# A change to a kernel

A Trainium2 kernel in raw Bass. Each change is traced through the code before it is run; then its result is given, and at the end why.

## The inputs

From the reference program:

~~~python
D_MODEL = 1024
BATCH = 1
SEQ = 256
DEPTH = 1
D_MIX = D_MODEL
D_POOL = D_MIX // 2
D_ATTN = D_MIX - D_POOL
POOL_WINDOWS = (2, 4, 8, 16)
N_POOL_GROUPS = len(POOL_WINDOWS)
POOL_GROUP_DIM = D_POOL // N_POOL_GROUPS
HEAD_DIM = 64
N_HEADS = D_ATTN // HEAD_DIM
DILATION_PAIRS = ((128, 1), (512, 4), (2048, 16))
Q_BLOCK = 128
D_PROJ_IN = D_POOL + 3 * D_ATTN
D_FF = 2816
N_MOD = 9
EPS = 1e-6
DEPTH_2 = 2
N_MIXERS = 2
N_HEADS_2 = D_MODEL // HEAD_DIM
MIX_WIDTH = N_HEADS_2 * HEAD_DIM
N_KV_A = max(1, N_HEADS_2 // 8)
N_KV_B = max(1, N_HEADS_2 // 4)
WINDOW = 128
MOBA_BLOCK = 256
MOBA_TOPK = 3
MOBA_Q_CHUNK = 16
ROPE_THETA = 10000.0
NORM_EPS = 1e-5
NEG = -1e30
N_LAYERS_A = (DEPTH_2 + 1) // 2
N_LAYERS_B = DEPTH_2 // 2
IN_A = 2 * MIX_WIDTH + 2 * N_KV_A * HEAD_DIM
IN_B = 2 * MIX_WIDTH + 2 * N_KV_B * HEAD_DIM
_drawn_inputs = setup_inputs
def setup_inputs(seed=0):
    out = dict(first_inputs(seed))
    for name, value in second_inputs(seed + 1).items():
        if name != "x":
            out[name + "_2"] = value
    return out
def setup_inputs(seed=0):
    import zlib
    import numpy as np
    out = dict(_drawn_inputs(seed))
    spreads = {}
    factors = {'b_ada': 2.69,
     'g_ffn1': 7.367,
     'g_mix': 4.872,
     'pool_scale': 5.284,
     'g_ffn2': 7.279,
     'norm_g_2': 8.0,
     'sinks_a_2': 5.317,
     'final_g_2': 2.943}
    for name, (base, spread) in spreads.items():
        noise = np.random.default_rng([zlib.crc32(name.encode()), seed]).standard_normal(out[name].shape)
        drawn = base * np.exp(spread * noise) if base else spread * noise
        out[name] = jnp.asarray(drawn.astype(out[name].dtype))
    for name, factor in factors.items():
        out[name] = (out[name] * factor).astype(out[name].dtype)
    return out
~~~

## The kernel

This version passes the check below. Parts that the changes do not touch are left out, as marked.

~~~python
from contextlib import ExitStack
import numpy as np
import concourse.bass as bass
from concourse import mybir
F32 = mybir.dt.float32
F32R = mybir.dt.float32r
ALU = mybir.AluOpType
ACT = mybir.ActivationFunctionType
AX_X = mybir.AxisListType.X
P = 128
S = 256
D = 1024
DC = D // P
F = 2816
UC = 256
UNIT = DC * UC
FB = F // UC
# ... lines 18 to 22 left out
MOD_UNITS = 9 * D // UC
MOD_START = 2 * D // UC
SW = 384
C_IDENT, C_ROT, C_DIST, C_MULT, C_WIN, C_CAUSAL = 0, 128, 256, 640, 1024, 1408
C_COS, C_SIN, C_COUNT, C_END = 1792, 2048, 2304, 2368
def shape_constants():
# ... lines 29 to 41 left out
    out[:, C_WIN:C_WIN + SW] = np.where((d >= 0) & (d < 128), 0.0, NEG)
    out[:, C_CAUSAL:C_CAUSAL + SW] = np.where(d >= 0, 0.0, NEG)
# ... lines 44 to 49 left out
        out[:, C_COUNT + 16 * g:C_COUNT + 16 * (g + 1)] = w / np.minimum(np.arange(16) + 1, w)
    return out
MIX_NORM = {"pool": 1, "window": 4, "causal": 5}
# ... lines 53 to 66 stand in the diff
            order += ["ROTK", "ROTQ", "Z0", "SC0"]
            for i in range(1, 4):
                order += [f"Q{i}", f"TPV{i - 1}", "ROTQ", f"Z{i}", f"SC{i}"]
            order += ["OUTA", "TPV3", "OUTB", "OUT1", "OUT2", "OUT3"]
        for what in order:
# ... lines 72 to 74 left out
            if kind in ("U", "K", "V", "KV", "Q", "Z", "W"):
                st.update(job=True, p=p, first=p == first_job)
# ... lines 77 to 89 left out
            elif kind in ("ROTK", "ROTQ"):
                st.update(r=r, p=p - 1 if kind == "ROTQ" else first_job)
                r += 1
            elif kind == "SC":
                st.update(h=h, local=h - first_head, rots=r, mods=mods, q=q)
# ... lines 95 to 101 stand in the diff
                y += 2
            elif kind in ("OUTA", "OUTB", "OUT"):
                st["u"] = u
                st["first_y"] = first_y
                if kind != "OUTA":
# ... lines 107 to 110 left out
        for st, after in zip(steps, steps[1:]):
            st["next"] = after
        if name == "pool":
            u += 3 * FB
        plans[name] = steps
# ... lines 116 to 126 stand in the diff
    return sum(n not in BY_ROWS for n in range(MOD_START, a + 1))
def slot_before(a):
    return max([n for n in range(MOD_START, a) if ADA_SLOT[n] == ADA_SLOT[a]], default=-1)
START_ORDER = (4, 0, 5, 1, 6, 2, 7, 3)
FFN_UNIT = (0, 3 * FB + 12)
FFN_NORM = (0, 2)
RESIDUAL = {1: 0, 2: 1, 3: 2, 5: 3}
def build(nc, x, c, w_ada, b_ada, g_ffn1, w1_gate, w1_up, w1_down, g_mix, w_in, w_pool, pool_scale, w_out,
          g_ffn2, w2_gate, w2_up, w2_down, g_final, norm_g_2, w_in_a_2, sinks_a_2, w_in_b_2, w_out_2,
          final_g_2, shape_consts, out):
    with ExitStack() as ctx:
        def sb(name, shape, dt=F32):
            return ctx.enter_context(nc.sbuf_tensor(name, shape, dt))
        def sem(name):
            return ctx.enter_context(nc.semaphore(name))
# ... lines 142 to 144 left out
        ada = sb("ada", [P, 2, DC, UC])
        macc = sb("macc", [P, 2, UC])
# ... lines 147 to 156 left out
        hhi = sb("hhi", [P, 2, S], F32R)
        hlo = sb("hlo", [P, 2, S], F32R)
        kraw = sb("kraw", [P, 2, S])
# ... lines 160 to 168 stand in the diff
        yhi = sb("yhi", [P, DC, S], F32R)
        ylo = sb("ylo", [P, DC, S], F32R)
        consts = sb("consts", [P, C_END])
        ones = sb("ones", [P, P])
        wpool = sb("wpool", [P, 4, P])
        biasT = sb("biasT", [P, 72])
        gainT = sb("gainT", [P, 60])
        cpad = sb("cpad", [P, DC, 32])
        mod = sb("mod", [P, 72])
# ... lines 178 to 192 left out
        acc = [ctx.enter_context(nc.psum_tensor(f"acc{i}", [P, 512], F32)) for i in range(4)]
        sc = [ctx.enter_context(nc.psum_tensor(f"sc{i}", [P, 512], F32)) for i in range(2)]
        tp0 = ctx.enter_context(nc.psum_tensor("tp0", [P, 512], F32))
        stat = ctx.enter_context(nc.psum_tensor("stat", [P, 512], F32))
        tp = [tp0, acc[2]]
        rot_ps = sc[0]
# ... lines 199 to 205 stand in the diff
        rope_c, rope_s = tn[:, 0:2], tn[:, 2:4]
# ... lines 207 to 212 stand in the diff
        rotation = consts[:, C_ROT:C_ROT + P]
        cos2 = cos_r.unsqueeze(1).to_broadcast([P, 2, S])
# ... lines 215 to 220 left out
        start_slots = [raw[:, n, :].rearrange("p (c n) -> p c n", c=DC) for n in (1, 2)] + [ada[:, 0], ada[:, 1]]
        ada_at = [ada[:, 0], ada[:, 1], xo[:, :, :].rearrange("p b n -> p (b n)").rearrange("p (c n) -> p c n", c=DC)]
        c_mul = cpad[:, :, 0:1].to_broadcast([P, DC, UC])
# ... lines 224 to 226 left out
        ffn_used = sem("ffn_used")
# ... lines 228 to 234 left out
        row_done = sem("row_done")
# ... lines 236 to 242 left out
        macc_done = sem("macc_done")
        mod_cols = sem("mod_cols")
        mod_done = sem("mod_done")
# ... lines 246 to 322 left out
        def _(sp):
            def load_unit(u, view, add=0, reps=None):
                if u >= NS or reps is not None:
                    sp.wait_ge(lo_done, u - NS + 1 + (3 * reps if reps is not None else 0))
                sp.dma_start(raw[:, u % NS, :].rearrange("p (c n) -> p c n", c=view.shape[1]),
                             view).then_inc(landed[u % NS], 16)
            def load_ada(a, reps=None):
# ... lines 330 to 336 stand in the diff
                    sp.wait_ge(x_t, DC)
                sp.dma_start(ada_at[ADA_SLOT[a]], w_ada_v[:, :, bass.ds(col, UC)]).then_inc(ada_in[ADA_SLOT[a]], 16)
            sp.dma_start(xo[:, :, :], x[0].rearrange("(b p) n -> p b n", p=P)).then_inc(x_in, 16)
            sp.dma_start(consts[:, 0:P], shape_consts[:, 0:P]).then_inc(consts_in, 16)
            sp.dma_start(rowsB[52:60, :], c.rearrange("a (k p) -> (a k) p", p=P)).then_inc(rows_in, 16)
            sp.dma_start(rowsB[0:8, :], g_ffn1.rearrange("a (k p) -> (a k) p", p=P)).then_inc(rows_in, 16)
            sp.dma_start(rowsA, b_ada.rearrange("a (k p) -> (a k) p", p=P)).then_inc(rows_in, 16)
            for n, a in enumerate(START_ORDER):
                if n == 7:
                    load_unit(0, ffn_w[0][0][:, :, 0:UC])
                if n >= 4:
                    sp.wait_ge(row_done, n - 3)
                sp.dma_start(start_slots[n % 4], w_ada_v[:, :, a * UC:(a + 1) * UC]).then_inc(ada0_in[n % 4], 16)
            sp.wait_ge(row_done, 5)
            load_unit(1, ffn_w[0][1][:, :, 0:UC])
            for f in range(2):
                base = FFN_UNIT[f]
                gate, up, down = ffn_w[f]
# ... lines 355 to 360 left out
                if first:
                    sp.wait_ge(row_done, 6)
                    load_unit(2, gate[:, :, UC:2 * UC])
                    load_unit(3, up[:, :, UC:2 * UC])
                    sp.wait_ge(row_done, MOD_START)
                    load_ada(8)
                    load_ada(9)
                    load_unit(4, down[:, 0:2, :])
                for start, end in ((1, 4), (4, FB - 1)) if first else ((0, 4), (4, FB - 1)):
                    with sp.Fori(start, end) as j:
                        u = base + 2
                        load_unit(u, gate[:, :, bass.ds(j * UC + UC, UC)], reps=j)
                        load_unit(u + 1, up[:, :, bass.ds(j * UC + UC, UC)], reps=j)
                        load_unit(u + 2, down[:, bass.ds(j * 2, 2), :], reps=j)
                        if first:
# ... lines 376 to 391 stand in the diff
                            continue
                        n = st["i"] if st["kind"] != "OUTB" else 0
                        if st["kind"] in ("OUTB", "OUT"):
                            load_unit(st["u"], out_w[name][:, :, n * UC:(n + 1) * UC])
                        else:
                            at = first_col[name][st["kind"]] + n * UC
                            load_unit(st["u"], in_w[name][:, :, at:at + UC])
                        for a in ada_after.get(st["u"], ()):
                            load_ada(a)
                if first:
                    sp.dma_start(fgain[:, :], final_g_2.rearrange("(a n) -> a n", a=1).to_broadcast([P, D])
                                 ).then_inc(late_in, 16)
                    sp.dma_start(sinks[:, :], sinks_a_2.to_broadcast([P, 16])).then_inc(late_in, 16)
            for j in range(4):
                sp.wait_ge(res_out, j + 1)
                sp.dma_start(out[0].rearrange("(b p) n -> p b n", p=P)[:, :, j * UC:(j + 1) * UC],
                             xo[:, :, j * UC:(j + 1) * UC]).then_inc(out_sent, 16)
            sp.wait_ge(out_sent, 64)
        @block.gpsimd
        def _(pool):
            steps = [0]
            def link(ins):
                steps[0] += 1
                ins.then_inc(pool_step, 1)
                pool.wait_ge(pool_step, steps[0])
            def product(a, reps=None):
                to = ada[:, ADA_SLOT[a]]
                pool.wait_ge(ada_in[ADA_SLOT[a]], ada_landings(a) + (16 * reps if reps is not None else 0))
                nc.gpsimd.tensor_tensor(to, to, c_mul, ALU.mult).then_inc(prod_done, 1)
            def add_squares(k):
                for m in range(1, 4):
# ... lines 423 to 426 left out
                    nc.gpsimd.tensor_tensor(std[:, :], first, sq[:, m], ALU.add).then_inc(sqs_done, 1)
            nc.gpsimd.memset(ones[:, :], 1.0).then_inc(set_done, 1)
            nc.gpsimd.memset(pw[:, :, :], 0.0).then_inc(set_done, 1)
            nc.gpsimd.memset(cpad[:, :, :], 0.0).then_inc(set_done, 1)
# ... lines 431 to 437 stand in the diff
                    pool.wait_ge(sm_read, h - 1)
                slope = 2.0 ** (-8.0 * (h + 1) / 8)
                link(nc.gpsimd.tensor_scalar(alibi[:, h % 2], consts[:, C_DIST:C_DIST + SW], -slope, None, ALU.mult))
                nc.gpsimd.tensor_tensor(alibi[:, h % 2], alibi[:, h % 2], consts[:, C_MULT:C_MULT + SW],
                                        ALU.add).then_inc(alibi_done, 1)
            def pooling(g):
                src = tmp[:, g]
                own = tmp[:, g, 8:8 + S]
                for i in range(g + 1):
                    to = pw[:, i % 2]
                    link(nc.gpsimd.tensor_tensor(to[:, 8:8 + S], src[:, 8:8 + S], src[:, 8 - 2 ** i:8 - 2 ** i + S],
# ... lines 449 to 461 left out
            pool.wait_ge(hlo_done, FB)
# ... lines 463 to 483 left out
        def _(act):
            def high(u, reps=None, by=None):
# ... lines 486 to 488 left out
                act.wait_ge(landed[u % NS], n + 16 * reps if reps is not None else n)
# ... lines 490 to 523 left out
            def job(st):
# ... lines 525 to 533 left out
                elif kind == "K":
                    to = kd[:, 2 * i:2 * i + 2] if mixer == "pool" else kraw[:, :, :]
# ... lines 536 to 575 left out
            def duplicate(st):
                act.wait_ge(rope_done, st["r"] + 1)
                for half in range(2):
                    for src in range(2):
                        if st["mixer"] == "window":
                            to, of = kd[64 * half:64 * half + 64, src], kraw[64 * src:64 * src + 64, 0]
                        else:
                            to, of = kd[64 * half:64 * half + 64, src::2], kraw[64 * src:64 * src + 64, :]
# ... lines 584 to 601 left out
            def probabilities(st, n):
                h = st["h"] + n
                act.wait_ge(tp_done, h + 1)
                nc.scalar.activation(probT[:, h % 2], tp[h % 2][:, 0:SW], ACT.Copy).then_inc(pt_done, 1)
# ... lines 606 to 663 left out
            def ffn(f):
                base, n0 = FFN_UNIT[f], FB * f
                done = (FB * 3 - 1) * f
                def silu(i, reps=None):
                    add = reps if reps is not None else 0
                    if n0 + i > 0:
                        act.wait_ge(hid_done, n0 + i + add)
                    nc.scalar.activation(silu_g, sc[0][:, :].rearrange("p (b n) -> p b n", b=2),
                                         ACT.Silu).then_inc(silu_done, 1)
                def hidden_high(i, reps=None, buf=0):
                    act.wait_ge(hid_done, n0 + i + 1 + (reps if reps is not None else 0))
                    nc.scalar.activation(hid_hi[buf][:, :, :], hidden, ACT.Copy).then_inc(hhi_done, 1)
                act.wait_ge(ffn_used, done + 1)
                silu(0)
                high(base + 3)
                act.wait_ge(ffn_used, done + 2)
# ... lines 680 to 682 left out
                with act.Fori(0, FB - 2) as j:
                    act.wait_ge(ffn_used, 3 * j + (done + 3))
                    silu(1, reps=j)
                    high(u + 3, reps=j)
                    act.wait_ge(ffn_used, 3 * j + (done + 4))
                    high(u + 4, reps=j)
                    act.wait_ge(ffn_used, 3 * j + (done + 5))
# ... lines 690 to 692 left out
                act.wait_ge(ffn_used, 3 * n + done + 3)
                silu(n + 1)
                high(u + 3 * n + 3)
                act.wait_ge(ffn_used, 3 * n + done + 4)
                hidden_high(n + 1, buf=1)
                high(u + 3 * n + 4)
                act.wait_ge(ffn_used, 3 * n + done + 5)
# ... lines 700 to 707 left out
            for at, g in ((8, g_mix), (16, g_ffn2), (32, norm_g_2), (48, pool_scale)):
                rows = g.rearrange("a (k p) -> (a k) p", p=P)
                act.dma_start(rowsB[at:at + rows.shape[0], :], rows).then_inc(rows_in, 16)
# ... lines 711 to 752 left out
        def _(dve):
            steps = [0]
            def link(ins):
                steps[0] += 1
                ins.then_inc(dve_step, 1)
                dve.wait_ge(dve_step, steps[0])
            def low(u, reps=None):
                if u >= UNITS:
                    return
                dve.wait_ge(hi_done, u + 1 + (3 * reps if reps is not None else 0))
                nc.vector.tensor_tensor(wlo[:, u % NS], raw[:, u % NS], whi[:, u % NS].bitcast(F32),
                                        ALU.subtract).then_inc(lo_done, 1)
            def residual(k, chunks=range(DC)):
                for m in chunks:
                    dve.wait_ge(delta, DC * RESIDUAL[k] + 2 * (m // 2) + 2)
                    bank = acc[m // 2] if k in (1, 3) else out_acc[RESIDUAL[k]][m // 2]
                    upd = bank[:, (m % 2) * S:(m % 2 + 1) * S]
                    if k == 5:
                        ins = nc.vector.tensor_tensor(hT[:, m], upd, hT[:, m], ALU.add)
                    else:
                        gate = mod[:, 40 + m:41 + m] if k == 2 else gate_h[:, k // 2, m:m + 1]
                        ins = nc.vector.scalar_tensor_tensor(out=hT[:, m], in0=upd, scalar=gate, in1=hT[:, m],
                                                             op0=ALU.mult, op1=ALU.add)
                    ins.then_inc(res_done, 1)
            def inverse_deviation(k):
                dve.wait_ge(std_done, k + 1)
# ... lines 779 to 784 stand in the diff
                            dve.wait_ge(nlo_done, DC * tnum[k] + m - 3)
                        nc.vector.scalar_tensor_tensor(out=tn[:, m % 4], in0=hT[:, m], scalar=norm_gain(k, m),
                                                       in1=rstd[:, :], op0=ALU.mult, op1=ALU.mult).then_inc(t_done, 1)
                    if m > 0:
                        n = m - 1
                        dve.wait_ge(nhi_done, DC * tnum[k] + n + 1)
                        nc.vector.scalar_tensor_tensor(out=nlo[:, n], in0=tn[:, n % 4], scalar=norm_shift(k, n),
                                                       in1=nhi[:, n].bitcast(F32), op0=ALU.add,
# ... lines 793 to 807 left out
            def plain_inverse():
                dve.wait_ge(plain_std, 1)
                link(nc.vector.reciprocal(rstd3, std[:, :]))
# ... lines 811 to 813 left out
                                                   in1=rstd3, op0=ALU.mult, op1=ALU.mult).then_inc(res_done, 1)
            def reduce_products(a, reps=None):
# ... lines 816 to 833 stand in the diff
                    out=coefA[:, k, lo:up], in0=mod[:, 24 * k + 8 + lo:24 * k + 8 + up], scalar=1.0,
                    in1=gainT[:, gain_col[k] + lo:gain_col[k] + up], op0=ALU.add, op1=ALU.mult)
            def copy_row(n):
                dve.wait_ge(row_done, n + 1)
                if n >= 2:
# ... lines 839 to 845 stand in the diff
                dve.wait_ge(mod_cols, 2 * i + 2)
                both = slice(2 * i, 2 * i + 2)
                nc.vector.tensor_tensor(mod[:, 0:16].rearrange("p (k n) -> p k n", k=2)[:, :, both],
                                        pair_ps[i][:, 0:4].rearrange("p (k n) -> p k n", k=2),
                                        biasT[:, 0:16].rearrange("p (k n) -> p k n", k=2)[:, :, both],
                                        ALU.add).then_inc(mod_done, 2)
                dve.wait_ge(mod_done, 2 * i + 2)
                link(coefficient(0, 2 * i, 2 * i + 2))
# ... lines 854 to 874 left out
            def rope(st):
# ... lines 876 to 879 left out
                if one:
                    src, ps = kraw[:, 0], rot_ps[:, 0:S]
                    a, b, to, co, si = rope_c[:, 0], rope_s[:, 0], kraw[:, 0], cos_r, sin_r
                else:
                    src = kraw[:, :, :] if st["kind"] == "ROTK" else qraw[:, :, :]
                    ps = rot_ps[:, :].rearrange("p (b n) -> p b n", b=2)
                    a, b, co, si = rope_c, rope_s, cos2, sin2
                    to = kraw[:, :, :] if st["kind"] == "ROTK" else qT[:, :, :]
# ... lines 888 to 891 left out
                nc.vector.tensor_tensor(to, a, b, ALU.add).then_inc(rope_done, 1)
            def masked_max(st, n):
# ... lines 894 to 899 left out
                else:
                    at = C_WIN if st["mixer"] == "window" else C_CAUSAL
# ... lines 902 to 941 left out
            def mixer(name):
                before, query = None, None
                for st in PLANS[name]:
# ... lines 945 to 983 left out
                    elif kind in ("OUTB", "OUT"):
# ... lines 985 to 989 left out
                        if st["i"] < 3 or name == "causal":
                            low(st["u"] + NS)
# ... lines 992 to 998 stand in the diff
                pair = acc[st["p"] % 2][:, :].rearrange("p (b n) -> p b n", b=2)
                nc.vector.tensor_tensor(pair, pair, rstd2, ALU.mult).then_inc(zr_done, 1)
            def gate(st):
                dve.wait_ge(job_out, st["p"] + 1)
                pair = acc[st["p"] % 2][:, :].rearrange("p (b n) -> p b n", b=2)
                nc.vector.scalar_tensor_tensor(out=sz[:, :, :], in0=sz[:, :, :], scalar=1.0, in1=pair, op0=ALU.add,
                                               op1=ALU.mult).then_inc(z_done, 1)
            def ffn(f):
                base, n0 = FFN_UNIT[f], FB * f
                done = (FB * 3 - 1) * f
                up_ps = sc[1][:, :].rearrange("p (b n) -> p b n", b=2)
                def hidden_product(i, reps=None):
                    add = reps if reps is not None else 0
                    dve.wait_ge(silu_done, n0 + i + 1 + add)
                    if n0 + i > 0:
                        dve.wait_ge(hlo_done, n0 + i + add)
                    nc.vector.tensor_tensor(hidden, silu_g, up_ps, ALU.mult).then_inc(hid_done, 1)
                def hidden_low(i, reps=None, buf=0):
                    dve.wait_ge(hhi_done, n0 + i + 1 + (reps if reps is not None else 0))
                    nc.vector.tensor_tensor(hid_lo[buf][:, :, :], hidden, hid_hi[buf][:, :, :].bitcast(F32),
                                            ALU.subtract).then_inc(hlo_done, 1)
                low(base + 3)
                dve.wait_ge(ffn_used, done + 2)
                hidden_product(0)
                low(base + 4)
                hidden_low(0)
# ... lines 1025 to 1031 stand in the diff
                        low(u + 3, reps=j)
                        dve.wait_ge(ffn_used, 3 * j + (done + 4))
                        hidden_product(1, reps=j)
                        low(u + 4, reps=j)
# ... lines 1036 to 1048 stand in the diff
                u = base + 2 + 3 * n
                low(u + 3)
                dve.wait_ge(ffn_used, 3 * n + done + 4)
                hidden_product(n + 1)
                hidden_low(n + 1, buf=1)
# ... lines 1054 to 1067 stand in the diff
                else:
                    for m in range(DC):
                        residual(3, (m,))
                        if m:
                            input_low(4, m - 1)
# ... lines 1073 to 1084 stand in the diff
            nc.vector.memset(tiny[:, 3:4], EPS1 * EPS2).then_inc(set_done, 1)
            dve.wait_ge(rows_t, 2)
            nc.vector.tensor_copy(biasT[:, :], sc[0][:, 0:72]).then_inc(gains_done, 1)
            nc.vector.tensor_copy(gainT[:, :], sc[0][:, 128:188]).then_inc(gains_done, 1)
            dve.wait_ge(c_done, 1)
            for m in range(DC):
                dve.wait_ge(x_t, 2 * (m // 2) + 2)
                nc.vector.tensor_copy(hT[:, m], acc[m // 2][:, (m % 2) * S:(m % 2 + 1) * S]).then_inc(res_done, 1)
# ... lines 1093 to 1103 left out
                pair_out(i)
                normalise_pair(i)
            low(1)
# ... lines 1107 to 1113 stand in the diff
            dve.wait_ge(mod_done, 32)
            link(coefficient(2))
            normalise(2)
            low(FFN_UNIT[1] + 2)
            ffn(1)
            low(FFN_UNIT[1] + 3 * FB + 2)
# ... lines 1120 to 1125 left out
            nc.vector.tensor_reduce(fst[:, 0], fss[:, :, :], AX_X, ALU.add).then_inc(fsum_done, 1)
# ... lines 1127 to 1135 left out
        def _(pe):
            mm = nc.tensor.matmul
# ... lines 1138 to 1141 left out
            def sum_squares(k, m, first, last=False):
                if m is None:
                    pe.wait_ge(sqs_done, 3 * k)
                else:
                    pe.wait_ge(sq_done, DC * k + m + 1)
                src = std[:, :] if m is None else sq[:, m % 4]
                mm(ss_ps, ones[:, :], src, start=first, stop=last).then_inc(ss_done, 1)
            def sums_within(k, n):
                if n == 6:
                    sum_squares(k, None, True)
                elif n == 7:
                    sum_squares(k, 4, False)
                    sum_squares(k, 5, False)
# ... lines 1155 to 1166 stand in the diff
                if n >= 2:
                    pe.wait_ge(macc_done, n - 1)
                for ch in range(DC):
                    part = slice(32 * (ch % 4), 32 * (ch % 4) + 32)
                    ins = mm(row_ps[n % 2][part, 0:UC], cpad[:, ch, :], start_slots[n % 4][:, ch, :], start=ch < 4,
                             stop=ch >= 4, skip_group_check=True)
                ins.then_inc(row_done, 1)
            def late_rows(a):
                pe.wait_ge(ada_in[ADA_SLOT[a]], ada_landings(a))
                pe.wait_ge(macc_done, a)
                for ch in range(DC):
                    part = slice(32 * (ch % 4), 32 * (ch % 4) + 32)
                    ins = mm(late_row_ps[part, 0:UC], cpad[:, ch, :], ada_at[ADA_SLOT[a]][:, ch, :], start=ch < 4,
                             stop=ch >= 4, skip_group_check=True)
                ins.then_inc(row_done, 1)
            def pair_sums(i):
                for at, n in ((2, 2 * i), (0, 2 * i + 1)):
                    pe.wait_ge(macc_done, n + 1)
# ... lines 1185 to 1187 left out
                    ins.then_inc(mod_cols, 1)
            def project(bank, slot, k=None, chunks=(0, 1), over=range(DC)):
                hi, lo = rows8(whi, slot), rows8(wlo, slot)
                order = [(m, ch) for m in chunks for ch in range(DC)]
                if k is not None:
                    order = [(m, ch) for ch in over for m in chunks]
                for m, ch in order:
                    if k is not None and m == 0:
                        pe.wait_ge(nlo_done, DC * tnum[k] + ch + 1)
                    at = slice(m * P, (m + 1) * P)
# ... lines 1198 to 1200 left out
            def project_rows(bank, slot, col, width, at0):
                hi, lo = rows8(whi, slot), rows8(wlo, slot)
                for b in range(2):
                    for ch in range(DC):
                        tok = slice(b * P, (b + 1) * P)
                        to = bank[:, at0 + b * width:at0 + (b + 1) * width]
# ... lines 1207 to 1212 left out
            def job(st):
# ... lines 1214 to 1238 left out
                if kind == "V":
                    ins = project_rows(bank, u % NS, 0, UC, 0)
# ... lines 1241 to 1245 left out
                    token_columns(MIX_NORM[st["mixer"]])
                    ins = project(bank, u % NS, chunks=(1,))
                elif kind == "Q" and st["next"]["kind"] == "TPV":
                    project(bank, u % NS, chunks=(0,))
                    if st["mixer"] == "pool":
                        pe.wait_ge(macc_done, 29)
                        pe.wait_ge(mod_done, 28)
                    transposes(st["next"], 0)
                    transposes(st["next"], 1)
                    ins = project(bank, u % NS, chunks=(1,))
                elif kind == "Z":
                    if st["mixer"] == "window" and st["i"] == 0:
                        pe.wait_ge(plain_sums, 1)
                        pe.wait_ge(rcol_done, 1)
                        mm(ss_ps, ones[:, :], plain_sq[0], start=True, stop=True).then_inc(plain_mm, 1)
# ... lines 1261 to 1274 left out
            def rotate(st):
# ... lines 1276 to 1280 left out
                if st["kind"] == "ROTK" and st["mixer"] == "window":
                    mm(rot_ps[:, 0:S], rotation, kraw[:, 0], start=True, stop=True).then_inc(rot_done, 1)
# ... lines 1283 to 1286 left out
            def scores(st, heads):
                if st["mixer"] == "pool":
                    pe.wait_ge(job_out, st["q"] + 1)
                    pe.wait_ge(mod_done, st["mods"])
# ... lines 1291 to 1310 left out
            def values(st, pair):
# ... lines 1312 to 1317 left out
                to = o_ps[pair]
                cols = [head_place(st["mixer"], st["local"] + 2 * pair + n)[2] for n in range(2)]
# ... lines 1320 to 1339 left out
            def out_product(st, j, m, chunks, first, last):
                hi, lo = rows8(whi, st["u"] % NS), rows8(wlo, st["u"] % NS)
                at = slice(m * P, (m + 1) * P)
                for ch in chunks:
                    if j == 0 and m == 0:
                        y_ready(st, ch)
                    to = out_acc[RESIDUAL[MIX_NORM[st["mixer"]] + 1]][j]
# ... lines 1347 to 1349 left out
            def out_rows(st, j, b, chunks, last):
                hi, lo = rows8(whi, st["u"] % NS), rows8(wlo, st["u"] % NS)
                tok = slice(b * P, (b + 1) * P)
                to = out_acc["last"][j][:, b * S:(b + 1) * S]
# ... lines 1354 to 1361 left out
            def residual_rows(j):
                for b in range(2):
                    for n in range(2):
                        at = b * S + n * P
                        mm(out_acc["last"][j][:, at:at + P], hT[:, 2 * j + n, b * P:(b + 1) * P], ident,
                           start=(b == 0 and n == 0), stop=False, skip_group_check=True)
            def out_step(st, before):
# ... lines 1369 to 1371 left out
                early, late = range(0, 6), range(6, 8)
                if kind in ("OUTA", "OUT"):
                    pe.wait_ge(lo_done, st["u"] + 1)
                    pe.wait_ge(job_out, st["jobs"] - (kind == "OUTA"))
# ... lines 1376 to 1402 left out
                if kind == "OUTB":
                    out_product(st, 0, 0, late, False, True).then_inc(delta, 1)
                    out_product(st, 0, 1, late, False, True).then_inc(delta, 1)
# ... lines 1406 to 1412 left out
            def mixer(name):
                before = None
                for st in PLANS[name]:
# ... lines 1416 to 1421 left out
                    elif kind == "SC":
                        if st["next"]["kind"] == "OUTA" and name == "pool":
# ... lines 1424 to 1428 left out
                    elif kind in ("OUTA", "OUTB", "OUT"):
                        out_step(st, before)
                    elif kind == "ROW":
                        late_rows(st["i"])
                    elif kind == "MOD":
                        ps = mod3_ps
                        if st["i"] == 30:
                            pe.wait_ge(sm_read, st["h"])
                            ps = mod2_ps
                        pe.wait_ge(mod_done, st["i"])
                        mod_sum(st["i"], ps[:, 0:2])
                        mod_sum(st["i"] + 1, ps[:, 2:4])
                    before = st
            def ffn(f):
                base, n0, k = FFN_UNIT[f], FB * f, FFN_NORM[f]
                def gate(u, i, reps=None, norm=None):
                    add = reps if reps is not None else 0
                    pe.wait_ge(lo_done, u + 1 + 3 * add)
                    if n0 + i > 0:
                        pe.wait_ge(silu_done, n0 + i + add)
                    if norm == 0:
                        project(sc[0], u % NS, norm, over=range(0, 2))
                        pair_sums(3)
                    project(sc[0], u % NS, norm, over=range(2 if norm == 0 else 0, DC)).then_inc(ffn_used, 1)
                def up(u, i, reps=None):
                    add = reps if reps is not None else 0
                    pe.wait_ge(lo_done, u + 1 + 3 * add)
                    if n0 + i > 0:
                        pe.wait_ge(hid_done, n0 + i + add)
                    project(sc[1], u % NS).then_inc(ffn_used, 1)
                def down(u, i, reps=None, buf=0):
                    add = reps if reps is not None else 0
                    hi, lo = rows2(whi, u % NS), rows2(wlo, u % NS)
                    first = reps is None and i == 0
                    pe.wait_ge(lo_done, u + 1 + 3 * add)
                    pe.wait_ge(hlo_done, n0 + i + 1 + add)
                    for m in range(DC):
                        for n in range(2):
                            at = slice(m * P, (m + 1) * P)
                            ins = split_product(acc[m // 2][:, (m % 2) * S:(m % 2 + 1) * S], hi[:, n, at], lo[:, n, at],
                                                hid_hi[buf][:, n], hid_lo[buf][:, n],
                                                first and m % 2 == 0 and n == 0, False)
                        yield m, ins
                gate(base, 0, norm=k)
# ... lines 1473 to 1518 stand in the diff
            nc.tensor.transpose(sc[0][:, 128:188], rowsB, ident[0:60, 0:60]).then_inc(rows_t, 1)
            pe.wait_ge(x_in, 16)
            for m in range(DC):
                for b in range(2):
                    at = (m % 2) * S + b * P
                    ins = nc.tensor.transpose(acc[m // 2][:, at:at + P], xo[:, b, m * P:(m + 1) * P], ident)
# ... lines 1525 to 1529 left out
            for m in range(DC):
                sum_squares(0, m, m == 0, m == DC - 1)
# ... lines 1532 to 1534 left out
                ada_rows(2 * i + 1)
                if i < 3:
                    pair_sums(i)
            ffn(0)
            pe.wait_ge(tables_in, 16)
            mixer("pool")
            sums_after(2)
            ffn(1)
            mixer("window")
            mixer("causal")
tnum = {0: 0, 1: 1, 2: 2, 4: 3, 5: 4}
z_pairs = {"window": 4, "causal": 12}
def y_chunk(st, n):
# ... lines 1548 to 1551 left out
        for st in PLANS[name]:
# ... lines 1553 to 1575 left out
~~~

## The check

Each version is built for the chip and then run in the instruction-level simulator with its race detector on. The run must end, and the outputs must be finite and agree with the reference within bounds. A version can fail by a data race, a semaphore race, a deadlock, NaN or inf, wrong values, a read of memory that it has not written, or a refusal by the build. The simulator fills memory that was never written with NaN and refuses most reads of bytes that still belong to an earlier tile.

## Change 1, to the kernel above

~~~diff
--- before.py
+++ after.py
@@ -53,14 +53,15 @@
 STAT = {4: 3, 5: 4}
 def mixer_plan():
     u, p, r, h, g, y, z = 3 * FB, 0, 0, 0, 0, 0, 0
-    mods = MOD_START
+    mods = 20
     plans = {}
     for name in ("pool", "window", "causal"):
         steps = []
         first_job, first_head, first_pair, first_y, first_rot = p, h, g, y, r
         if name == "pool":
-            order = ["U0", "ROW23", "U1", "MOD22", "ROW24", "K0", "ROW25", "K1", "MOD24", "ROW26", "V0", "ROW27", "Q0",
-                     "MOD26", "ROW28", "W0", "W1", "V1", "SC0", "Q1", "TPV0", "SC1", "OUTA", "TPV1", "OUTB", "ROW29",
+            order = ["U0", "ROW20", "U1", "ROW21", "K0", "MOD20", "ROW22", "K1", "ROW23", "V0", "MOD22", "ROW24",
+                     "Q0", "ROW25", "W0", "MOD24", "ROW26", "W1", "ROW27", "V1", "SC0", "Q1", "TPV0", "SC1", "OUTA",
+                     "TPV1", "OUTB", "MOD26", "ROW28", "ROW29",
                      "OUT1", "MOD28", "ROW30", "OUT2", "ROW31", "OUT3", "MOD30"]
         else:
             order = ["KV0", "Q0"] if name == "window" else ["K0", "V0", "Q0"]
@@ -95,7 +96,6 @@
                 h += 4
             elif kind == "MOD":
                 st["h"] = h
-                mods = 22
             elif kind == "TPV":
                 st.update(h=first_head + 4 * i, g=g, y=y, local=4 * i)
                 g += 2
@@ -116,11 +116,11 @@
     assert u == 3 * FB + 12 + 3 * FB + 13 + 14
     return plans, u
 PLANS, UNITS = mixer_plan()
-BY_ROWS = range(20, 32)
-ADA_SLOT = {a: 1 if 9 <= a < 20 else a % 2 for a in range(MOD_START, MOD_UNITS)}
-ADA_SLOT.update({a: (0, 2, 1)[(a - 20) % 3] for a in BY_ROWS})
+BY_ROWS = range(19, 32)
+ADA_SLOT = {a: 1 if 9 <= a < 19 else a % 2 for a in range(MOD_START, MOD_UNITS)}
+ADA_SLOT.update({a: (0, 2, 1)[(a - 19) % 3] for a in BY_ROWS})
 def macc_slot(a):
-    return a % 2 if a in BY_ROWS else ADA_SLOT[a]
+    return a - 10 if 10 <= a < 19 else a - 34 if a >= 34 else None
 def ada_landings(a):
     return 16 * sum(ADA_SLOT[n] == ADA_SLOT[a] for n in range(MOD_START, a + 1))
 def products(a):
@@ -160,9 +160,8 @@
         kd = sb("kd", [P, 4, S])
         qraw = sb("qraw", [P, 2, S])
         qT = sb("qT", [P, 2, S])
-        vv = sb("vv", [P, 2, 512])
+        vp = sb("vp", [P, 10, UC])
         sz = sb("sz", [P, 2, S])
-        prob = sb("prob", [P, 4, SW])
         probT = sb("probT", [P, 2, SW])
         alibi = sb("alibi", [P, 2, SW])
         og = sb("og", [P, 2, S])
@@ -199,7 +198,7 @@
         out_acc = {1: [acc[0], acc[1]] * 2, 3: [acc[1], acc[0]] * 2, "last": [acc[1], acc[0], acc[2], acc[3]]}
         o_ps = [acc[3], stat]
         ss_ps = stat[:, 0:S]
-        mod1_ps, mod2_ps, mod3_ps = stat[:, S:S + 4], sc[0][:, 0:4], acc[3][:, 0:4]
+        mod1_ps, mod2_ps, mod3_ps = stat[:, S:S + 16], sc[0][:, 0:8], acc[3][:, 0:4]
         row_ps = acc[0:2]
         late_row_ps = tp0
         pair_ps = [tp0, acc[2], acc[3], sc[1]]
@@ -207,6 +206,9 @@
         cos_r, sin_r, rstd3 = sq[:, 0], sq[:, 1], sq[:, 2]
         rcol_ps = stat[:, S + 8:S + 10]
         plain_sq = [tmp[:, m, 0:S] for m in range(4)] + [pw[:, m, 0:S] for m in range(2)] + [og[:, m] for m in range(2)]
+        vv = vp[:, 0:4, :].rearrange("p (b k) n -> p b (k n)", b=2)
+        prob = vp[:, 4:10, :].rearrange("p k n -> p (k n)").rearrange("p (s n) -> p s n", s=4)
+        sums_at = vp[:, :, :].rearrange("p k n -> p (k n)")
         rowsA = kd[0:72, 0, 0:P]
         rowsB = kd[0:60, 1, 0:P]
         ident = consts[:, C_IDENT:C_IDENT + P]
@@ -330,7 +332,7 @@
                 col = a * UC if reps is None else reps * UC + a * UC
                 last = slot_before(a)
                 if last in BY_ROWS:
-                    sp.wait_ge(row_done, MOD_START + last - 20 + 1)
+                    sp.wait_ge(row_done, MOD_START + last - 19 + 1)
                 elif last >= 0:
                     sp.wait_ge(macc_done, last + 1 + (reps if reps is not None else 0))
                 elif ADA_SLOT[a] == 2:
@@ -376,16 +378,17 @@
                             load_ada(10, reps=j - 1)
                     if end == 4 and first:
                         sp.dma_start(consts[:, P:C_END], shape_consts[:, P:C_END]).then_inc(tables_in, 16)
+                        load_ada(19)
                         load_ada(20)
-                        load_ada(21)
                     elif end == 4:
                         load_ada(34)
                         load_ada(35)
                 load_unit(base + 32, down[:, 2 * (FB - 1):2 * FB, :])
                 if first:
                     sp.dma_start(wpool[:, :, :], w_pool[0].rearrange("g c d -> c g d")).then_inc(wpool_in, 16)
-                    ada_after = {3 * FB: (19,), 3 * FB + 2: (22,), 3 * FB + 3: (23,), 3 * FB + 4: (24, 25), 3 * FB + 5: (26,),
-                                 3 * FB + 6: (27,), 3 * FB + 7: (28,), 3 * FB + 10: (29,), 3 * FB + 11: (30, 31)}
+                    ada_after = {3 * FB: (21,), 3 * FB + 2: (22,), 3 * FB + 3: (23,), 3 * FB + 4: (24,), 3 * FB + 5: (25,),
+                                 3 * FB + 6: (26,), 3 * FB + 7: (27,), 3 * FB + 8: (28,), 3 * FB + 9: (29,),
+                                 3 * FB + 10: (30,), 3 * FB + 11: (31,)}
                 for name in ("pool",) if first else ("window", "causal"):
                     for st in PLANS[name]:
                         if "u" not in st or st["kind"] == "OUTA":
@@ -431,7 +434,7 @@
             pool.wait_ge(c_done, 1)
             product(8)
             product(9)
-            with pool.Fori(0, FB - 1) as j:
+            with pool.Fori(0, FB - 2) as j:
                 product(10, reps=j)
             def bias(h):
                 if h >= 2:
@@ -779,6 +782,10 @@
                 link(nc.vector.reciprocal(rstd[:, :], std[:, :]))
             def normalise(k):
                 inverse_deviation(k)
+                if k == 1:
+                    mod_out(16, mod2_ps, 4)
+                    dve.wait_ge(mod_done, 20)
+                    link(coefficient(1))
                 for m in range(DC + 1):
                     if m < DC:
                         if m >= 4:
@@ -816,18 +823,17 @@
                 add = reps if reps is not None else 0
                 dve.wait_ge(prod_done, products(a) + add)
                 slot = macc_slot(a)
-                last = max([n for n in range(a) if (n % 2 if n < MOD_START else macc_slot(n)) == slot], default=-1)
-                if last >= 0:
-                    dve.wait_ge(mod_cols, last + 1 + add)
-                nc.vector.tensor_reduce(macc[:, slot], ada[:, slot].rearrange("p c n -> p n c"), AX_X,
+                if slot is None:
+                    dve.wait_ge(mod_cols, a - 1)
+                    to = macc[:, a % 2]
+                else:
+                    to = sums_at[:, slot * UC:(slot + 1) * UC] if reps is None else sums_at[:, bass.ds(reps * UC + slot * UC, UC)]
+                nc.vector.tensor_reduce(to, ada[:, ADA_SLOT[a]].rearrange("p c n -> p n c"), AX_X,
                                         ALU.add).then_inc(macc_done, 1)
-            def mod_out(a, count=2, reps=None):
-                n = 2 * count
-                dve.wait_ge(mod_cols, a + count + (reps if reps is not None else 0))
-                late = reps is None and 19 <= a
-                ps = (mod3_ps if late and 22 <= a < 30 else mod2_ps if late and a < 32 else mod1_ps)[:, 0:n]
-                at = 2 * a if reps is None else reps * 2 + 2 * a
-                nc.vector.tensor_tensor(mod[:, bass.ds(at, n)], ps, biasT[:, bass.ds(at, n)],
+            def mod_out(a, ps, count=2):
+                dve.wait_ge(mod_cols, a + count)
+                cols = slice(2 * a, 2 * (a + count))
+                nc.vector.tensor_tensor(mod[:, cols], ps[:, 0:2 * count], biasT[:, cols],
                                         ALU.add).then_inc(mod_done, count)
             def coefficient(k, lo=0, up=8):
                 return nc.vector.scalar_tensor_tensor(
@@ -839,7 +845,7 @@
                     dve.wait_ge(mod_cols, n - 1)
                 nc.vector.tensor_copy(macc[:, n % 2], row_ps[n % 2][:, 0:UC]).then_inc(macc_done, 1)
             def copy_late_row(a):
-                dve.wait_ge(row_done, MOD_START + a - 20 + 1)
+                dve.wait_ge(row_done, MOD_START + a - 19 + 1)
                 dve.wait_ge(mod_cols, a - 1)
                 nc.vector.tensor_copy(macc[:, a % 2], late_row_ps[:, 0:UC]).then_inc(macc_done, 1)
             def pair_out(i):
@@ -992,7 +998,7 @@
                     elif kind == "ROW":
                         copy_late_row(st["i"])
                     elif kind == "MOD":
-                        mod_out(st["i"])
+                        mod_out(st["i"], mod2_ps if st["i"] == 30 else mod3_ps)
                     before = st
             def scale_z(st):
                 dve.wait_ge(job_done, st["p"] + 1)
@@ -1025,7 +1031,6 @@
                 if f == 0:
                     reduce_products(8)
                     reduce_products(9)
-                    mod_out(8, 1)
                 for start, end in ((0, FB - 2),) if f == 0 else ((0, 2), (2, 6), (6, FB - 2)):
                     with dve.Fori(start, end) as j:
                         u = base + 2
@@ -1036,13 +1041,11 @@
                         hidden_low(1, reps=j)
                         low(u + 5, reps=j)
                         if f == 0:
-                            mod_out(9, 1, reps=j)
                             reduce_products(10, reps=j)
                     if end == 2:
                         reduce_products(32)
                         reduce_products(33)
                     elif end == 6:
-                        mod_out(32)
                         reduce_products(34)
                         reduce_products(35)
                 n = FB - 2
@@ -1054,14 +1057,13 @@
                 low(u + 4)
                 if f == 0:
                     low(u + 5)
-                    mod_out(9 + n, 1)
-                    reduce_products(10 + n)
                 if f == 1:
-                    mod_out(34)
+                    mod_out(32, mod1_ps, 4)
                     dve.wait_ge(mod_done, MOD_UNITS)
                     link(nc.vector.tensor_scalar(gate_h[:, 1], mod[:, 64:72], 0.5, None, ALU.mult))
                 else:
-                    dve.wait_ge(mod_done, 19)
+                    mod_out(8, mod1_ps, 8)
+                    dve.wait_ge(mod_done, 16)
                     link(nc.vector.tensor_scalar(gate_h[:, 0], mod[:, 16:24], 0.5, None, ALU.mult))
                 if f == 0:
                     residual(1)
@@ -1073,12 +1075,7 @@
                     input_low(4, DC - 1)
                     low(u + 5)
                 if f == 0:
-                    copy_late_row(20)
-                    copy_late_row(21)
-                    mod_out(19, 1)
-                    dve.wait_ge(mod_done, 20)
-                    link(coefficient(1))
-                    mod_out(20)
+                    copy_late_row(19)
             nc.vector.memset(tiny[:, 0:1], EPS1)
             nc.vector.memset(tiny[:, 1:2], EPS2)
             nc.vector.memset(tiny[:, 2:3], 0.0)
@@ -1107,7 +1104,6 @@
             low(2)
             ffn(0)
             normalise(1)
-            copy_late_row(22)
             low(FFN_UNIT[0] + 3 * FB + 2)
             dve.wait_ge(tables_in, 16)
             mixer("pool")
@@ -1155,12 +1151,12 @@
             def sums_after(k):
                 sum_squares(k, 6, False)
                 sum_squares(k, 7, False, True)
-            def mod_sum(a, to, reps=None):
-                pe.wait_ge(macc_done, a + 1 + (reps if reps is not None else 0))
+            def mod_sum(a, to):
+                pe.wait_ge(macc_done, a + 1)
                 slot = macc_slot(a)
+                sums = macc[:, a % 2] if slot is None else vp[:, slot]
                 for n in range(2):
-                    ins = mm(to[:, n:n + 1], macc[:, slot, n * P:(n + 1) * P], ones[:, 0:1],
-                             start=True, stop=True)
+                    ins = mm(to[:, n:n + 1], sums[:, n * P:(n + 1) * P], ones[:, 0:1], start=True, stop=True)
                 ins.then_inc(mod_cols, 1)
             def ada_rows(n):
                 pe.wait_ge(ada0_in[n % 4], 16 * (n // 4 + 1))
@@ -1473,46 +1469,29 @@
                 up(base + 1, 0)
                 gate(base + 2, 1)
                 up(base + 3, 1)
-                if f == 0:
-                    mod_sum(8, mod1_ps[:, 0:2])
                 for m, ins in down(base + 4, 0):
                     if m == DC - 1:
                         ins.then_inc(ffn_used, 1)
-                if f == 0:
-                    pe.wait_ge(mod_done, 9)
-                    mod_sum(9, mod1_ps[:, 0:2])
-                for start, end in ((1, FB - 1),) if f == 0 else ((1, 3), (3, FB - 1)):
-                    with pe.Fori(start, end) as j:
-                        gate(base + 2, 1, reps=j)
-                        up(base + 3, 1, reps=j)
-                        for m, ins in down(base + 4, 0, reps=j):
-                            if m == DC - 1:
-                                ins.then_inc(ffn_used, 1)
-                        if f == 0:
-                            pe.wait_ge(mod_done, 9 + j)
-                            mod_sum(9, mod1_ps[:, 0:2], reps=j)
-                    if end == 3:
-                        mod_sum(32, mod1_ps[:, 0:2])
-                        mod_sum(33, mod1_ps[:, 2:4])
-                if f == 1:
-                    pe.wait_ge(mod_done, 34)
-                    mod_sum(34, mod1_ps[:, 0:2])
-                    mod_sum(35, mod1_ps[:, 2:4])
+                with pe.Fori(1, FB - 1) as j:
+                    gate(base + 2, 1, reps=j)
+                    up(base + 3, 1, reps=j)
+                    for m, ins in down(base + 4, 0, reps=j):
+                        if m == DC - 1:
+                            ins.then_inc(ffn_used, 1)
+                first_unit, count = (8, 8) if f == 0 else (32, 4)
+                for n in range(count):
+                    mod_sum(first_unit + n, mod1_ps[:, 2 * n:2 * n + 2])
                 for m, ins in down(base + 32, FB - 1, buf=1):
                     ins.then_inc(delta, 1)
-                    if f == 0 and m == 5:
-                        mod_sum(19, mod2_ps[:, 0:2])
-                    if f == 0:
-                        sums_within(1, m)
                 if f == 0:
-                    late_rows(20)
-                    late_rows(21)
-                if f == 0:
+                    pe.wait_ge(mod_done, 16)
+                    sum_squares(1, None, True)
+                    sum_squares(1, 4, False)
+                    sum_squares(1, 5, False)
+                    late_rows(19)
                     sums_after(1)
-                    pe.wait_ge(mod_done, 20)
-                    mod_sum(20, mod2_ps[:, 0:2])
-                    mod_sum(21, mod2_ps[:, 2:4])
-                    late_rows(22)
+                    for n in range(4):
+                        mod_sum(16 + n, mod2_ps[:, 2 * n:2 * n + 2])
             pe.wait_ge(consts_in, 16)
             pe.wait_ge(rows_in, 128)
             nc.tensor.transpose(sc[0][:, 0:72], rowsA, ident[0:72, 0:72]).then_inc(rows_t, 1)
~~~

### Trace

1. The hunks, in order.
 - Plan: `mods = 20`. The pool order now carries ROW20 to ROW31 and MOD20 to MOD30, and `mods = 22` is gone.
 - `BY_ROWS` becomes 19..31. `ADA_SLOT` shifts, and `macc_slot` gives 0..8 for units 10..18, 0 and 1 for 34 and 35, else None.
 - SBUF: `vv` and `prob` become views of `vp` [P,10,256], with `sums_at` a flat view.
 - PSUM: `mod1_ps` grows to 16 columns of `stat`, `mod2_ps` to 8 columns of `sc[0]`.
 - SP: the `row_done` base is 19, `load_ada(19)` and `load_ada(20)` come early, and `ada_after` is re-spaced.
 - Pool engine: the product loop has one trip fewer.
 - DVE: `normalise(1)` takes units 16..19. `reduce_products` writes `vp`. `mod_out` takes a bank and a count. The late copies in `ffn` shrink to 19, and `copy_late_row(22)` goes.
 - PE: `mod_sum` reads `macc` or `vp`. The sums leave the FFN loop, and the end of `ffn(0)` is rewritten.

2. Space and views. `vv` held 1024 floats and `prob` 1536. `vp` holds 2560, so there is no growth. `vp[:, 4:10]` is 1536 = 4×384. Slot 8 ends at float 2304, inside the tensor.

3. Loop counts, FB = 11. The Pool loop runs j = 0..8, giving units 10..18. SP calls `load_ada(10, reps=j - 1)` for j = 1..9, the same nine units. DVE's `Fori(0, FB - 2)` reduces the same nine, at `reps*UC`: trip 0 writes floats 0..255, trip 4 writes 1024..1279, trip 8 writes 2048..2303. `products(10)` = 3, so the trips wait for `prod_done` 3..11, and two products plus nine give 11. These counts agree.

4. Do the sums outlive reuse of `ada[:,1]` and `vp`? `load_ada(10, reps)` waits `macc_done` 10 + reps, the reduce of the preceding unit. `mod_sum(a)` waits `macc_done` a+1 and precedes the pool mixer's jobs on PE, whose results gate later writes of `vv` and `prob`. For 34 and 35, the earlier readers of `vv` on PE finish before the FFN results that DVE has waited on. Closed on the printed lines.

5. Bank `stat` in `ffn(0)`. PE puts units 8..15 in columns 256..271. DVE runs `mod_out(8, mod1_ps, 8)` after `mod_cols` 16, giving `mod_done` 16. PE then has `pe.wait_ge(mod_done, 16)` before `sum_squares(1, None, True)`. The Trainium skill says two engines on one bank and quadrant at once is an error, and that a starting matmul clears bits over the whole bank. The wait orders the read, and each matmul of a mod sum is finished by itself. Closed.

6. End of `ffn(0)`. `late_rows(19)` waits `macc_done` 19, reached by unit 18's reduce. `row_done` becomes 9. `copy_late_row(19)` waits `row_done` 8+0+1 = 9 and `mod_cols` 18. PE goes on to `mod_sum(16)` and `mod_sum(17)`, giving `mod_cols` 18, so the copy proceeds and `macc_done` = 20. `mod_sum(19)` then passes, `mod_cols` = 20, and `normalise(1)` runs its `mod_out(16, mod2_ps, 4)`. `inverse_deviation(1)` needs only `sums_after(1)`, which PE issues earlier. `sc[0]` was read by silu before the last `down`, through `hlo_done`. No cycle here.

7. Adaptive loads. Unit 21 has slot 1, last 18, wait `macc_done` 19. Unit 22 has slot 0, last 19, wait `row_done` 9. Unit 23 has slot 2, last 20, wait `row_done` 10. Unit 32 has slot 0, last 31, wait `row_done` 8+12+1 = 21, and 8 start rows plus 13 late rows is 21. Consistent.

8. Pool mixer, early part. `late_rows(20)` waits `macc_done` 20, met. Each ROW raises `row_done` on PE and its copy raises `macc_done` on DVE. MOD20 waits `mod_done` 20, met by `normalise(1)`. It reads units 20 and 21, copied as ROW20 and ROW21 before it. ROW22's copy waits `mod_cols` 21 and MOD20 brings it to 22. ROW23's copy waits 22. MOD22 follows ROW23, and MOD24 follows ROW25. ROW26 and ROW27 then have copies waiting `mod_cols` 25 and 26, met by MOD24. At V1 the row copies have reached unit 27 and the mods unit 25.

9. Do fixed numbers in untouched code still fit the new order? In `job`, PE has `elif kind == "Q" and st["next"]["kind"] == "TPV":`, and inside it, for pool, `pe.wait_ge(macc_done, 29)` and `pe.wait_ge(mod_done, 28)` before `transposes(st["next"], 0)`. The diff does not touch these lines. The new order still has "Q1", "TPV0", so pool's Q1 enters this branch.

10. Count `macc_done` at that point. Start rows: 8. Reduces of 8..18: 11, total 19. Copy of 19: 20. Copies of ROW20 to ROW27: 8, total 28. The wait asks for 29. In the passing code the count was 8 + 12 reduces + copies 20..22 + ROW23 to ROW28 = 29, an exact match.

11. Can the 29th increment come from elsewhere? It belongs to `copy_late_row(28)`, which waits `row_done` 8+28-19+1 = 18. That is raised by PE's `late_rows(28)`, at ROW28. ROW28 now stands after OUTB, behind Q1 in PE's in-order stream. DVE meets ROW28 after OUTB too, and the next reduces are in `ffn(1)`. So PE waits for a DVE copy that waits for a later PE instruction.

12. The second wait fails likewise. `mod_done` at Q1 is 20 + 2 + 2 + 2 = 26 after MOD20, MOD22, MOD24. The 27th and 28th come from MOD26, whose PE sums follow OUTB. Either wait alone stops PE on every schedule.

13. Remaining place: MOD26 on `acc[3]`, also `o_ps[0]`, after OUTB. OUTB's late chunks wait for `y_ready`, downstream of those outputs. It is not reached in any case.

14. Weighing. The data paths through `vp`, `stat` and `sc[0]` are ordered up to V1 as far as printed, and no earlier race or refusal was found. The stale thresholds 29 and 28 at pool's Q1 are certain and met on every schedule. The forecast is that PE stops there, the other engines queue behind it, and the run deadlocks.

Verdict before the run: it deadlocks (chance of passing: 3 in 100).

### Result

The version deadlocked.

~~~text
DeadlockException: Deadlock detected!
simulate(): machine quiescent with 22 timeline(s) still parked — deadlock:
  core 0 I-1636: parked on SemWait { wait: SyncWait { sync_type: semaphore, id: 167, ant_name: Some("pv_done"), wait_mode: sem_ge_imm, wait_value: Some(1), wait_reg: None }, receive_overhead_ns: 11 }
  core 0 I-220: parked on SemWait { wait: SyncWait { sync_type: semaphore, id: 116, ant_name: Some("row_done"), wait_mode: sem_ge_imm, wait_value: Some(18), wait_reg: None }, receive_overhead_ns: 0 }
  core 0 I-3788: parked on SemWait { wait: SyncWait { sync_type: semaphore, id: 126, ant_name: Some("macc_done"), wait_mode: sem_ge_imm, wait_value: Some(29), wait_reg: None }, receive_overhead_ns: 12 }
  core 0 I-470: parked on SemWait { wait: SyncWait { sync_type: semaphore, id: 161, ant_name: Some("sm_read"), wait_mode: sem_ge_imm, wait_value: Some(5), wait_reg: None }, receive_overhead_ns: 35 }
  core 0 I-736: parked on SemWait { wait: SyncWait { sync_type: semaphore, id: 165, ant_name: Some("tp_done"), wait_mode: sem_ge_imm, wait_value: Some(1), wait_reg: None }, receive_overhead_ns: 8 }
[cut]
~~~

## Trying a fix

Steps 9 to 12 found this fault: I-3788 is PE's `macc_done` 29 wait at pool's Q1. The `row_done` 18 wait fits SP's `load_ada(31)`. ROW27 and MOD24 precede Q1, so guarding `tp0` and `acc[3]` needs 28 and 26. The message is cut.

~~~diff
--- before.py
+++ after.py
@@ -1245,6 +1245,6 @@
                     project(bank, u % NS, chunks=(0,))
                     if st["mixer"] == "pool":
-                        pe.wait_ge(macc_done, 29)
-                        pe.wait_ge(mod_done, 28)
+                        pe.wait_ge(macc_done, 28)
+                        pe.wait_ge(mod_done, 26)
                     transposes(st["next"], 0)
                     transposes(st["next"], 1)
~~~

Both counts are reached before Q1, and the next increments of each semaphore need PE work after OUTB, so the waits still cover the last early readers of `tp0` and `acc[3]`. After OUTB, MOD26 brings `mod_cols` to 28, which admits the copies of ROW28 and ROW29. The remaining risk is a fixed count in left-out code, or a reader of `acc[3]` or `tp0` not ordered before the moved steps. A pass is more likely than not. Chance of passing: 80 in 100.

The patched version passed the check.

The run confirms that 28 and 26 are reached and that the order behind them passes with the race detector on; the patched version was not run on a chip. The patch cures the fault and gives up no part of the change: the two waits still cover every row copy and mod sum placed before Q1. The new spacing of the rows and sums after OUTB was not tested alone.

## Why change 1 failed

The deciding rule comes from the code: a semaphore wait whose increment needs an instruction that lies behind it on the same in-order engine never ends. Before the change, ROW28 and MOD26 stood ahead of Q1 in PE's stream, so 29 and 28 were both reachable. A chip would hang as well (not run), since the Trainium skill's page on debugging hangs names unsatisfiable semaphore waits as a cause.

The trace in hindsight. The forecast was right, by the real cause. Steps 9 to 12 decided it, and they hold: 28, 18 and 26 stand when recounted, as do 9 in step 6 and 21 in step 7. Step 4 rested partly on lines left out, those of the attention writers of `vv` and `prob`. Step 13 left `acc[3]` open, and the failing run does not reach it; the patched version runs MOD26 after OUTB and passes.

To carry over. When units are moved in a plan that several engines follow, recount every literal semaphore threshold in untouched code between the old and new positions, and check that the last increment needed does not depend on an instruction behind the wait on the same engine.
